# A change to a kernel

A Trainium2 kernel in raw Bass. Each change is traced through the code before it is run; then its result is given, and at the end why.

## The inputs

From the reference program:

~~~python
D_MODEL = 2048
BATCH = 1
SEQ = 512
DEPTH = 1
CHUNK = 64
W_A = D_MODEL // 2
W_B = D_MODEL // 2
D_MIX = W_A + W_B
H_A = 8
D_K = W_A // H_A
D_V = W_A // H_A
CONV_WIDTH = 31
N_IN = 4 * W_A + 3 * W_B
EPS = 1e-6
LB_FLOOR = 1e-30
kernel_name = "hgrn2_conformer_hybrid_trunk"
_drawn_inputs = setup_inputs
def setup_inputs(seed: int = 0) -> dict:
    key = jax.random.key(seed)
    ks = jax.random.split(key, 12)
    f32 = jnp.float32
    x = jax.random.normal(ks[0], (BATCH, SEQ, D_MODEL), f32)
    pre_norm_g = 1.0 + 0.05 * jax.random.normal(ks[1], (DEPTH, D_MODEL), f32)
    post_norm_g = 1.0 + 0.05 * jax.random.normal(ks[2], (DEPTH, D_MODEL), f32)
    w_in = jax.random.normal(ks[3], (DEPTH, D_MODEL, N_IN), f32) * D_MODEL ** -0.5
    lb_logits = 0.5 * jax.random.normal(ks[4], (DEPTH, W_A), f32)
    hg_norm_g = 1.0 + 0.05 * jax.random.normal(ks[5], (DEPTH, D_V), f32)
    dw_kernel = jax.random.normal(ks[6], (DEPTH, CONV_WIDTH, W_B), f32) * CONV_WIDTH ** -0.5
    dw_bias = 0.02 * jax.random.normal(ks[7], (DEPTH, W_B), f32)
    conv_ln_g = 1.0 + 0.05 * jax.random.normal(ks[8], (DEPTH, W_B), f32)
    conv_ln_b = 0.02 * jax.random.normal(ks[9], (DEPTH, W_B), f32)
    w_out = jax.random.normal(ks[10], (DEPTH, D_MIX, D_MODEL), f32) * D_MIX ** -0.5
    return {"x": x, "pre_norm_g": pre_norm_g, "post_norm_g": post_norm_g, "w_in": w_in,
            "lb_logits": lb_logits, "hg_norm_g": hg_norm_g, "dw_kernel": dw_kernel,
            "dw_bias": dw_bias, "conv_ln_g": conv_ln_g, "conv_ln_b": conv_ln_b, "w_out": w_out}
def setup_inputs(seed=0):
    import zlib
    import numpy as np
    out = dict(_drawn_inputs(seed))
    spreads = {}
    factors = {'dw_bias': 3.836, 'conv_ln_g': 2.777, 'conv_ln_b': 7.651}
    for name, (base, spread) in spreads.items():
        noise = np.random.default_rng([zlib.crc32(name.encode()), seed]).standard_normal(out[name].shape)
        drawn = base * np.exp(spread * noise) if base else spread * noise
        out[name] = __import__('jax').numpy.asarray(drawn.astype(out[name].dtype))
    for name, factor in factors.items():
        out[name] = (out[name] * factor).astype(out[name].dtype)
    return out
~~~

## The kernel

This version passes the check below. Parts that the changes do not touch are left out, as marked.

~~~python
from contextlib import ExitStack
import concourse.bass as bass
from concourse import mybir
def build_layer(nc, x, pre_norm_g, post_norm_g, w_in, lb_logits, hg_norm_g, dw_kernel, dw_bias,
                conv_ln_g, conv_ln_b, w_out, out):
    fp32, fp32r, i8 = mybir.dt.float32, mybir.dt.float32r, mybir.dt.int8
    ALU, ACT, AX = mybir.AluOpType, mybir.ActivationFunctionType, mybir.AxisListType
    ds = bass.ds
    P = 128
    _, T, D = x.shape
    W_A = lb_logits.shape[1]
    W_B = dw_bias.shape[1]
    TAPS = dw_kernel.shape[1]
    H = W_A // P
    J = W_B // P
    KT = D // P
    HK = KT // 2
    TT = T // P
    UW = HK * P
    RING = 4
    EPS, LB_FLOOR = 1e-6, 1e-30
    Q_SCALE = float(P) ** -0.5
    LN2_50 = 34.657359027997264
    WARM = 24
    AHEAD = 2
    CONV_T, HEAD_T = 3, 4
    CONV_U, HEAD_U = 2 * CONV_T, 2 * HEAD_T
    N_HEAD = J * CONV_U
    N_OUT = N_HEAD + H * HEAD_U
    CHUNKS = D // 512
    OUT_U = (W_A + W_B) // (2 * P)
    N_END = N_OUT + CHUNKS * OUT_U
    COL_Q, COL_F, COL_V, COL_GA = 0, W_A, 2 * W_A, 3 * W_A
    COL_U, COL_UG, COL_GB = 4 * W_A, 4 * W_A + W_B, 4 * W_A + 2 * W_B
    CONV_COLS = (COL_UG, COL_U)
    HEAD_COLS = (COL_F, COL_Q, COL_GB, COL_GA)
    VW = 2 * P
    VK = UW // VW
    LEVELS = {0: 64, 1: 32, 4: 4}
    MID_K, MID_Q = 2, 3
    WHOLE = 2
    RUN, GROUP = 8, 32
    GROUPS = P // GROUP
    MID_W = [GROUP - RUN * (i + 1) for i in range(3)]
    MID_AT = [GROUPS * sum(MID_W[:i]) for i in range(4)]
    MID = MID_AT[3]
    NEAR = 3 * P // 2
    NEAR_COPIES = 4
    MID_COPIES = 6
    COPIES = NEAR_COPIES + WHOLE + MID_COPIES + 1
    FOUR_MASK, TWO_MASK, NEAR_MASK = MID, MID + P // 2, MID + P
    HALF = T // 2
    PAIRS = [0, 1, 2] + [H // 2 + q for q in range(J // 2)] + [3]
    MIX_AT = [2 * q + r for q in PAIRS for r in range(2)]
    ctx = ExitStack()
    with ctx:
        def sb(name, shape, dt=fp32):
            return ctx.enter_context(nc.sbuf_tensor(name, shape, dt))
        def sems(names):
            return [ctx.enter_context(nc.semaphore(n)) for n in names.split()]
        h_hi = sb("h_hi", [P, KT * T], fp32r)
        h_lo = sb("h_lo", [P, KT * T], fp32r)
        w_raw = sb("w_raw", [P, RING * UW])
        w_hi = sb("w_hi", [P, RING * UW], fp32r)
        w_lo = sb("w_lo", [P, RING * UW], fp32r)
        mix = sb("mix", [P, KT * T])
        gates = sb("gates", [P, J * T])
        work = sb("work", [P, 20 * T + HALF])
        def part(n, k=1):
            return work[:, n * T:(n + k) * T]
        t1, t2, t3, t4 = (part(n) for n in range(4))
# ... lines 72 to 75 left out
        SQ_U = 6
# ... lines 77 to 79 left out
        PADW = TAPS - 1 + T
# ... lines 81 to 83 left out
        gcol = work[:, T:T + KT]
        stage = work[:, 4 * T:4 * T + 3 * P]
        ident = sb("ident", [P, P])
# ... lines 87 to 91 left out
        NPAR = TAPS + 4
        par = sb("par", [P, NPAR * J + 1])
        par3 = par[:, 0:NPAR * J].rearrange("p (n j) -> p n j", j=J)
        HGC = NPAR * J
# ... lines 96 to 100 left out
        ebl = sb("ebl", [P, TT])
        ssq = sb("ssq", [P, TT * CHUNKS])
        rst = sb("rst", [P, 2 * TT])
        epsb = sb("epsb", [P, 1])
        EPSB = epsb[:, 0:1]
        near_mask = mask[:, NEAR_MASK:]
        banks = ctx.enter_context(nc.psum_tensor("banks", [P, 8 * 512], fp32))
        def bank(n, k=1):
            return banks[:, n * 512:(n + k) * 512]
        def x_banks(tt):
            return bank(0, 4) if tt == 1 else bank(4, 4)
        def x_half(tt, half):
            return mix[:, tt * D + half * UW:tt * D + (half + 1) * UW].rearrange("p (k t) -> p k t", t=P)
        def h_half(h, tt, half):
            return h[:, :].rearrange("p (k t) -> p k t", t=T)[:, half * HK:(half + 1) * HK, tt * P:(tt + 1) * P]
        LV0, LV1, XB, OB = bank(4), bank(5), bank(6), bank(7)
        (x_in0, x_in1, x_in2, x_in3, gain_in, par_in, res_in, stored) = sems(
            "x_in0 x_in1 x_in2 x_in3 gain_in par_in res_in stored")
        x_in = [x_in0, x_in1, x_in2, x_in3]
        raw_in = sems("raw_in0 raw_in1 raw_in2 raw_in3")
        (hi_done, lo_done, unit_done) = sems("hi_done lo_done unit_done")
        (pool_c, ident_ready, masks_ready, par_t, par_ready, lb_v, lb_s) = sems(
            "pool_c ident_ready masks_ready par_t par_ready lb_v lb_s")
        (gain_t, gain_col, eps_ready, x_ss, x_rst, x_scaled, x_tr, x_norm, x_hi, x_lo) = sems(
            "gain_t gain_col eps_ready x_ss x_rst x_scaled x_tr x_norm x_hi x_lo")
        (ug_s, ug_taken, glu_ready, u_taken, gb_taken, tap_ready, tap_done, ysum_done) = sems(
            "ug_s ug_taken glu_ready u_taken gb_taken tap_ready tap_done ysum_done")
        (mean_done, cen_done, csq_done, vacc_done, var_done, lnr_s) = sems(
            "mean_done cen_done csq_done vacc_done var_done lnr_s")
        (ln_x, ln_v, ln_s, ln_sig) = sems("ln_x ln_v ln_s ln_sig")
        (gate_taken, gate_s, gate_ls, gate_sig, gate_ready) = sems(
            "gate_taken gate_s gate_ls gate_sig gate_ready")
        (hc_ready, f_s, f_v, f_la, key_ready, q_taken, v_taken) = sems(
            "hc_ready f_s f_v f_la key_ready q_taken v_taken")
# ... lines 135 to 143 left out
        def cut(t, m, odd):
            return t.rearrange("p (g two m) -> p g two m", two=2, m=m)[:, :, odd, :]
        def mid(t, i, blocks=TT):
            t = t.rearrange("p (c x) -> p c x", c=blocks)[:, :, MID_AT[i]:MID_AT[i + 1]]
            return t.rearrange("p c (g w) -> p c g w", g=GROUPS)
        def after(t, i, blocks=TT):
            return t.rearrange("p (c g x) -> p c g x", c=blocks, g=GROUPS)[:, :, :, RUN * (i + 1):]
        def runs(t, m):
            return t.rearrange("p (g m) -> p g m", m=m)
        def every_block(m, blocks=TT):
            return m.rearrange("p (one t) -> p one t", one=1).broadcast_to([P, blocks, m.shape[1]])
        def out_parts(tt):
            w = 512 if tt == TT - 1 else D
            return [(a, a + w) for a in range(0, D, w)]
        def run_pairs(m):
            return [(2 * m * r, m * r) for r in range(P // (2 * m))]
        def held(eng, value):
            return value if isinstance(value, int) else eng.to_reg(value)
        @block.sync
        def _(sp):
            def load_unit(n, slot, src, width):
                sp.dma_start(w_raw[:, slot * UW:(slot + 1) * UW].rearrange("p (k c) -> p k c", c=width),
                             src.rearrange("(k p) c -> p k c", p=P)).then_inc(raw_in[slot], 16)
            def in_unit(n, slot, half, col):
                load_unit(n, slot, w_in[0, half * UW:(half + 1) * UW, ds(col, P)], P)
            def conv_loads(i, first=False):
                for r in range(2):
                    for s in range(CONV_U):
                        m = CONV_U * r + s
                        n = 2 * CONV_U * i + m
                        if first and m == 2:
                            x_load(2)
                            x_load(3)
                        if first and m == RING:
                            par_loads()
                        if not (first and m < RING):
                            cut_before = held(sp, n - RING + 1)
                            sp.wait_ge(raw_in[m % RING], 16)
                            sp.wait_ge(lo_done, cut_before)
                        if s < 4:
                            in_unit(n, m % RING, s % 2, CONV_COLS[s // 2] + (2 * i + r) * P)
                        else:
                            k = VK * (2 * r + s - 4)
                            load_unit(n, m % RING, w_in[0, k * P:(k + VK) * P, ds(COL_V + i * VW, VW)], VW)
            def x_load(tt):
                sp.dma_start(mix[:, tt * D:(tt + 1) * D], x[0, tt * P:(tt + 1) * P, :]).then_inc(x_in[tt], 16)
            def par_loads():
                dwr = dw_kernel[0].rearrange("w (j c) -> (w j) c", c=P)
                R1 = TAPS * J - P
                sp.dma_start(stage[:, 0:P], dwr[0:P, :]).then_inc(par_in, 16)
                sp.dma_start(stage[0:R1, P:2 * P], dwr[P:TAPS * J, :]).then_inc(par_in, 16)
                sp.dma_start(stage[R1:R1 + J, P:2 * P], dw_bias[0].rearrange("(j c) -> j c", c=P)).then_inc(par_in, 16)
                for n, v in enumerate((conv_ln_g, conv_ln_b, lb_logits)):
                    sp.dma_start(stage[n * J:(n + 1) * J, 2 * P:3 * P], v[0].rearrange("(j c) -> j c", c=P)).then_inc(par_in, 16)
                sp.dma_start(stage[3 * J:3 * J + 1, 2 * P:3 * P], hg_norm_g).then_inc(par_in, 16)
            x_load(0)
            x_load(1)
# ... lines 201 to 203 left out
            with sp.Fori(0, H) as h:
                for u in range(HEAD_U):
                    n = N_HEAD + HEAD_U * h + u
                    cut_before = held(sp, n - RING + 1)
                    sp.wait_ge(raw_in[u % RING], 16)
                    sp.wait_ge(lo_done, cut_before)
                    in_unit(n, u % RING, u % 2, HEAD_COLS[u // 2] + h * P)
            with sp.Fori(0, CHUNKS) as c:
                for s in range(OUT_U):
                    n = N_OUT + OUT_U * c + s
                    cut_before = held(sp, n - RING + 1)
                    sp.wait_ge(raw_in[s % RING], 16)
                    sp.wait_ge(lo_done, cut_before)
                    load_unit(n, s % RING, w_out[0, 2 * P * PAIRS[s]:2 * P * (PAIRS[s] + 1), ds(c * 512, 512)], 512)
            parts = 0
            for tt in range(TT):
                for a, b in out_parts(tt):
                    parts += 1
                    sp.wait_ge(y_out, parts)
                    sp.dma_start(out[0, tt * P:(tt + 1) * P, a:b], mix[:, tt * D + a:tt * D + b]).then_inc(stored, 16)
            sp.wait_ge(stored, 16 * parts)
        @block.gpsimd
        def _(pool):
            g = nc.gpsimd
            count = [0]
            def link(ins):
                count[0] += 1
                ins.then_inc(pool_c, 1)
                pool.wait_ge(pool_c, count[0])
            link(g.memset(ones[:], 1.0))
            link(g.memset(ident[:], 1.0))
            g.affine_select(out=ident[:], in_=ident[:], pattern=[[-1, P]], compare_op=ALU.is_equal,
                            fill=0.0, base=0, channel_multiplier=1).then_inc(ident_ready, 1)
            link(g.memset(mask[:], 1))
            def lo_unit(n, s):
                pool.wait_ge(hi_done, n + 1)
                a = slice(s * UW, (s + 1) * UW)
                g.tensor_tensor(w_lo[:, a], w_raw[:, a], w_hi[:, a].bitcast(fp32), ALU.subtract).then_inc(lo_done, 1)
            def mask_step(n, second):
                if n < 3:
                    w = mask[:, MID_AT[n]:MID_AT[n + 1]].rearrange("p (g w) -> p g w", g=GROUPS)
                    first, then = [[-GROUP, GROUPS], [0, MID_W[n]]], [[GROUP, GROUPS], [0, MID_W[n]]]
                    low, base = -RUN * n, RUN * (n + 1) - 1
                elif n < 5:
                    m, at = ((4, FOUR_MASK), (2, TWO_MASK))[n - 3]
                    w = mask[:, at:at + P // 2].rearrange("p (g m) -> p g m", m=m)
                    first, then = [[-2 * m, P // (2 * m)], [0, m]], [[2 * m, P // (2 * m)], [0, m]]
                    low, base = 0, m - 1
                else:
                    w = near_mask.rearrange("p (g m) -> p g m", m=2)
                    first, then = [[-2, P // 2], [0, 2]], [[2, P // 2], [1, 2]]
                    low, base = 0, 0
                if not second:
                    return g.affine_select(out=w, in_=w, pattern=first, compare_op=ALU.is_ge, fill=0.0, base=low,
                                           channel_multiplier=1)
                return g.affine_select(out=w, in_=w, pattern=then, compare_op=ALU.is_ge, fill=0.0, base=base,
                                       channel_multiplier=-1)
            PEEL = 3
            for n in range(PEEL * RING):
                lo_unit(n, n % RING)
                if 4 <= n < 10:
                    link(mask_step(n - 4, False))
                    link(mask_step(n - 4, True))
            g.memset(probs, 0.0).then_inc(masks_ready, 1)
            with pool.Fori(PEEL, N_END // RING) as i:
                for s in range(RING):
                    lo_unit(RING * i + s, s)
        @block.scalar
        def _(act):
            A = nc.scalar.activation
            def hi_unit(n, slot, q, first=False, squares=None):
                act.wait_ge(raw_in[slot], 16 * (q + 1))
                if squares is not None:
                    act.wait_ge(norm_done, squares)
                if not first:
                    act.wait_ge(unit_done, n - RING + 1)
                a = slice(slot * UW, (slot + 1) * UW)
                A(w_hi[:, a], w_raw[:, a], ACT.Copy).then_inc(hi_done, 1)
            def softplus_of_abs(src, tmp, sem, base):
                A(tmp, src, ACT.Abs).then_inc(sem, 1)
                act.wait_ge(sem, base + 1)
                A(tmp, tmp, ACT.Exp, scale=-1.0).then_inc(sem, 1)
                act.wait_ge(sem, base + 2)
                A(tmp, tmp, ACT.Ln, bias=1.0).then_inc(sem, 1)
            nc.scalar.preload_act_table_set("natural_log_exp_and_others")
            act.dma_start(grow, pre_norm_g[0].rearrange("(k c) -> k c", c=P)).then_inc(gain_in, 16)
            def x_stats(tt):
                act.wait_ge(x_in[tt], 16)
                A(gates[:, 0:D], mix[:, tt * D:(tt + 1) * D], ACT.Square, accum_out=ssq[:, tt:tt + 1]).then_inc(x_ss, 1)
                act.wait_ge(x_ss, 2 * tt + 1)
                A(rst[:, tt:tt + 1], ssq[:, tt:tt + 1], ACT.Ln, scale=1.0 / D, bias=EPSB).then_inc(x_ss, 1)
                act.wait_ge(x_ss, 2 * tt + 2)
                A(rst[:, tt:tt + 1], rst[:, tt:tt + 1], ACT.Exp, scale=-0.5).then_inc(x_rst, 1)
            def x_hi_part(tt, half):
                act.wait_ge(x_norm, 2 * tt + half + 1)
                A(h_half(h_hi, tt, half), x_half(tt, half), ACT.Copy).then_inc(x_hi, 1)
            act.wait_ge(eps_ready, 1)
            x_stats(0)
            x_stats(1)
            hi_unit(0, 0, 0, first=True)
            x_hi_part(0, 0)
            hi_unit(1, 1, 0, first=True)
            x_hi_part(0, 1)
            x_hi_part(1, 0)
            x_hi_part(1, 1)
            x_stats(2)
            hi_unit(2, 2, 0, first=True)
            x_stats(3)
            hi_unit(3, 3, 0, first=True)
            for tt in (2, 3):
                x_hi_part(tt, 0)
                x_hi_part(tt, 1)
            act.wait_ge(lb_v, 1)
            A(lbw[:, 0:H], lbw[:, 0:H], ACT.Exp).then_inc(lb_s, 1)
            act.wait_ge(lb_v, 5)
            A(lbp[:, 0:H], lbw[:, H:2 * H], ACT.Ln, scale=-1.0, bias=1.0).then_inc(lb_s, 1)
            A(lbw[:, 3 * H:4 * H], lbw[:, 2 * H:3 * H], ACT.Ln).then_inc(lb_s, 1)
            def take_v(i):
                act.wait_ge(unit_done, 2 * CONV_U * (i + 1))
                A(mix[:, ds(2 * i * T, 2 * T)].rearrange("p (a c k) -> p c a k", a=2, k=P),
                  bank(4, TT).rearrange("p (c n) -> p c n", n=512)[:, :, 0:VW].rearrange("p c (a k) -> p c a k", k=P), ACT.Copy).then_inc(v_taken, 1)
            def conv_channel(i, r, first):
                j = 2 * i + r
# ... lines 327 to 345 left out
            def ln_square(j):
                act.wait_ge(cen_done, J)
                if j >= 2:
                    act.wait_ge(vacc_done, j - 1)
                A((t1, t2)[j % 2], mix[:, (H + j) * T:(H + j + 1) * T], ACT.Square).then_inc(csq_done, 1)
            def ln_rstd():
                act.wait_ge(var_done, 1)
                A(lnr, bank(3), ACT.Ln, scale=1.0 / W_B, bias=EPSB).then_inc(lnr_s, 1)
                act.wait_ge(lnr_s, 1)
                A(lnr, lnr, ACT.Exp, scale=-0.5).then_inc(lnr_s, 1)
            def ln_tile(j, s):
                if s == 0:
                    act.wait_ge(gb_taken, j + 1)
                    act.wait_ge(ln_v, 7 * j + 2)
                    A(t3, t1, ACT.Abs).then_inc(ln_s, 1)
                    A(t4, gates[:, ds(j * T, T)], ACT.Abs).then_inc(ln_s, 1)
                    act.wait_ge(ln_s, 4 * j + 2)
                    A(part(2, 2), part(2, 2), ACT.Exp, scale=-1.0).then_inc(ln_s, 1)
                    act.wait_ge(ln_s, 4 * j + 3)
                    A(part(2, 2), part(2, 2), ACT.Ln, bias=1.0).then_inc(ln_s, 1)
                if s == 1:
                    act.wait_ge(ln_v, 7 * j + 5)
                    A(t3, t3, ACT.Exp).then_inc(ln_sig, 1)
            def own(h, u, first):
                base = N_HEAD + HEAD_U * h
                if u == 2:
                    act.wait_ge(unit_done, base + 2)
                    if not first:
                        act.wait_ge(head_done, h - 1) if not isinstance(h, int) or h > 1 else None
                    softplus_of_abs(bank(0), t1, f_s, 3 * h)
                if u == 3:
                    act.wait_ge(f_v, 8 * h + 2)
                    if not first:
                        act.wait_ge(kdec_ready, h)
                        act.wait_ge(qdec_ready, h)
                    A(key, t3, ACT.Exp, scale=-1.0, bias=hcur[:, 0:1]).then_inc(key_ready, 1)
                    A(t1, t2, ACT.Abs, bias=hcur[:, 2:3]).then_inc(f_la, 1)
                    act.wait_ge(f_la, 3 * h + 1)
                    A(t1, t1, ACT.Exp, scale=-1.0).then_inc(f_la, 1)
# ... lines 385 to 448 left out
            def head_step(h, u, q0, squares=None):
                base = N_HEAD + HEAD_U * h
                hi_unit(base + u + AHEAD, (u + AHEAD) % RING, q0 + (u + AHEAD) // RING,
                        squares=squares if u == SQ_U + 1 else None)
# ... lines 453 to 460 left out
            def head_rest(h, first):
                for u in range(HEAD_U):
                    head_step(h, u, N_HEAD // RING + 2 * h, squares=h)
                    if first and u == 0:
                        ln_rstd()
                    late(h - 1, u, first)
                    own(h, u, False)
                    if u in (4, 5):
                        ln_tile(h - 1, u - 4)
# ... lines 470 to 472 left out
            def mix_hi(at):
                m = MIX_AT[at]
                act.wait_ge(unit_done, N_OUT - 1 if at < HK else N_OUT)
                if m < H:
                    act.wait_ge(head_done, m + 1)
                else:
                    act.wait_ge(ln_v, 7 * (m - H + 1))
                A(h_hi[:, at * T:(at + 1) * T], mix[:, m * T:(m + 1) * T], ACT.Copy).then_inc(mhi_done, 1)
            def take_sq(c, tt):
                if c < CHUNKS - 1:
                    act.wait_ge(y_taken, TT * c + tt + 1)
                else:
                    act.wait_ge(y_mm, (TT - 1) * c + tt + 1)
                if c:
                    act.wait_ge(y_sq, TT * (c - 1) + tt + 1)
                A(part(tt), bank(4 * (c % 2) + tt), ACT.Square, accum_out=ssq[:, tt * CHUNKS + c:tt * CHUNKS + c + 1]).then_inc(y_sq, 1)
            def out_hi(c, s):
                n = N_OUT + OUT_U * c + s + AHEAD
                if n < N_END:
                    hi_unit(n, n % RING, n // RING)
            for at in range(6):
                mix_hi(at)
            for s in range(OUT_U):
# ... lines 496 to 504 left out
                if s == 5:
                    act.dma_start(gates[:, 0:D], post_norm_g[0].partition_broadcast(P)).then_inc(gain_in, 16)
            for c in range(1, CHUNKS):
                for s in range(OUT_U):
                    out_hi(c, s)
                    if c == 1 and s == 0:
                        act.wait_ge(mlo_done, KT)
                        for tt in range(TT):
                            act.dma_start(work[:, 4 * T + tt * D:4 * T + (tt + 1) * D], x[0, tt * P:(tt + 1) * P, :]).then_inc(res_in, 16)
                    if s in (1, 2):
                        take_sq(c - 1, 2 * s - 2)
                        take_sq(c - 1, 2 * s - 1)
            for tt in range(TT):
                take_sq(CHUNKS - 1, tt)
                act.wait_ge(y_ssum, tt + 1)
                A(rst[:, tt:tt + 1], rst[:, TT + tt:TT + tt + 1], ACT.Ln, scale=1.0 / D, bias=EPSB).then_inc(y_rs, 1)
                act.wait_ge(y_rs, 2 * tt + 1)
                A(rst[:, tt:tt + 1], rst[:, tt:tt + 1], ACT.Exp, scale=-0.5).then_inc(y_rs, 1)
        @block.vector
        def _(dve):
            V = nc.vector
            V.memset(epsb[:], EPS).then_inc(eps_ready, 1)
            V.memset(apad[0][:, 0:TAPS - 1], 0.0)
            V.memset(apad[1][:, 0:TAPS - 1], 0.0)
            def x_scale(tt):
                dve.wait_ge(x_rst, tt + 1)
                for half in range(2):
                    a = mix[:, tt * D + half * UW:tt * D + (half + 1) * UW]
                    V.tensor_scalar(a, a, rst[:, tt:tt + 1], None, ALU.mult).then_inc(x_scaled, 1)
            def x_gain(tt, half):
                dve.wait_ge(x_tr, 2 * tt + half + 1)
                g = gcol[:, half * HK:(half + 1) * HK].rearrange("p (k one) -> p k one", one=1)
                V.tensor_tensor(x_half(tt, half),
                                x_banks(tt)[:, half * UW:(half + 1) * UW].rearrange("p (k t) -> p k t", t=P),
                                g.broadcast_to([P, HK, P]), ALU.mult).then_inc(x_norm, 1)
            def x_lo_part(tt, half):
                dve.wait_ge(x_hi, 2 * tt + half + 1)
                V.tensor_tensor(h_half(h_lo, tt, half), x_half(tt, half), h_half(h_hi, tt, half).bitcast(fp32),
                                ALU.subtract).then_inc(x_lo, 1)
            dve.wait_ge(ident_ready, 1)
            V.tensor_copy(ones_r[:, :], ones[:, :])
            dve.wait_ge(gain_t, 1)
            V.tensor_copy(gcol, bank(0)[:, 0:KT]).then_inc(gain_col, 1)
            dve.wait_ge(gain_col, 1)
            x_scale(0)
            x_gain(0, 0)
            x_scale(1)
            x_gain(0, 1)
            x_gain(1, 0)
            x_gain(1, 1)
            for half in range(2):
                x_lo_part(0, half)
                x_lo_part(1, half)
            x_scale(2)
            x_scale(3)
            for tt in (2, 3):
                x_gain(tt, 0)
                x_gain(tt, 1)
                x_lo_part(tt, 0)
                x_lo_part(tt, 1)
            dve.wait_ge(par_t, 1)
            V.tensor_copy(par[:, :], bank(2)[:, 0:NPAR * J + 1]).then_inc(par_ready, 1)
            dve.wait_ge(par_ready, 1)
            lgt = par3[:, TAPS + 3, :]
            V.tensor_tensor(lbw[:, 0:H], lgt, lgt, ALU.subtract).then_inc(lb_v, 1)
            dve.wait_ge(lb_s, 1)
            V.reciprocal(lbw[:, H:2 * H], lbw[:, 0:H]).then_inc(lb_v, 1)
            dve.wait_ge(lb_v, 2)
            V.tensor_tensor(lbw[:, 0:H], lbw[:, 0:H], lbw[:, H:2 * H], ALU.mult).then_inc(lb_v, 1)
            dve.wait_ge(lb_v, 3)
            V.tensor_tensor(lbw[:, H:2 * H], lbw[:, 0:H], lbw[:, 0:H], ALU.subtract).then_inc(lb_v, 1)
            dve.wait_ge(lb_v, 4)
            V.tensor_scalar(lbw[:, 2 * H:3 * H], lbw[:, H:2 * H], LB_FLOOR, 2.0 ** 50, ALU.max, ALU.mult).then_inc(lb_v, 1)
            dve.wait_ge(lb_s, 3)
            V.tensor_scalar(lbp[:, H:2 * H], lbw[:, 3 * H:4 * H], LN2_50, None, ALU.subtract).then_inc(lb_v, 1)
            dve.wait_ge(lb_v, 6)
            V.tensor_tensor(lbp[:, 2 * H:3 * H], lbp[:, 0:H], lbp[:, H:2 * H], ALU.subtract).then_inc(lb_v, 1)
            def conv_taps(j, r, a, b):
                acc = bank(2 + r)
                tp = tap[:, r * (TAPS + 1):(r + 1) * (TAPS + 1)]
                for w in range(a, b):
                    src = apad[r][:, w:w + T]
                    if w == 0:
                        V.tensor_scalar(acc, src, tp[:, 0:1], tp[:, TAPS:TAPS + 1], ALU.mult, ALU.add).then_inc(tap_done, 1)
                    else:
                        dve.wait_ge(tap_done, TAPS * j + w)
                        dst = acc if w < TAPS - 1 else mix[:, ds((H + j) * T, T)]
                        V.scalar_tensor_tensor(dst, src, tp[:, w:w + 1], acc, ALU.mult, ALU.add).then_inc(tap_done, 1)
            def add_to_sum(j, first):
                dve.wait_ge(tap_done, TAPS * (j + 1))
                y = mix[:, ds((H + j) * T, T)]
                if first:
                    V.tensor_copy(lnr, y).then_inc(ysum_done, 1)
                else:
                    dve.wait_ge(ysum_done, j)
                    V.tensor_tensor(lnr, lnr, y, ALU.add).then_inc(ysum_done, 1)
            def finish_conv(j, r, s, first):
                a, b = ((11, 17), (17, 23), (23, 27), (27, TAPS))[s]
                conv_taps(j, r, a, b)
                if s == 3:
                    add_to_sum(j, first)
            def conv_channel(j, r, first, second):
                for s in range(CONV_U):
                    if s == 2:
                        dve.wait_ge(ug_s, 3 * (j + 1))
                        V.scalar_tensor_tensor(glu, bank(0), 0.0, glu, ALU.min, ALU.subtract).then_inc(ug_taken, 1)
                    if s < 4 and not first:
                        finish_conv(j - 1, 1 - r, s, second)
                    if s == 4:
                        dve.wait_ge(glu_ready, j + 1)
                        dve.wait_ge(unit_done, CONV_U * j + 4)
                        V.tensor_tensor(apad[r][:, TAPS - 1:], bank(1), glu, ALU.mult).then_inc(u_taken, 1)
                        V.tensor_copy(tap[:, r * (TAPS + 1):(r + 1) * (TAPS + 1)], par3[:, 0:TAPS + 1, j]).then_inc(tap_ready, 1)
                        dve.wait_ge(u_taken, j + 1)
# ... lines 619 to 627 left out
            def centre():
                dve.wait_ge(mean_done, 1)
                for j in range(J):
                    y = mix[:, (H + j) * T:(H + j + 1) * T]
                    V.scalar_tensor_tensor(y, bank(2), -1.0 / W_B, y, ALU.mult, ALU.add).then_inc(cen_done, 1)
            def add_squares(j0, j1):
                for j in range(j0, j1):
                    dve.wait_ge(csq_done, j + 1)
                    sq = (t1, t2)[j % 2]
                    if j:
                        dve.wait_ge(vacc_done, j)
                        V.tensor_tensor(t3, t3, sq, ALU.add).then_inc(vacc_done, 1)
                    else:
                        V.tensor_copy(t3, sq).then_inc(vacc_done, 1)
# ... lines 642 to 728 left out
            def level_times(h, a, b, odd, what):
                for n in range(a, b):
                    dve.wait_ge(lev_e, 8 * h + n + 1)
                    if n in LEVELS:
                        m = LEVELS[n]
                        V.tensor_tensor(cut(lev[n], m, odd), cut(lev[n], m, odd), cut(what, m, odd), ALU.mult)
                    elif n == MID_K and not odd:
                        V.tensor_tensor(lev[n], lev[n], what, ALU.mult)
                    elif n == MID_Q and odd:
                        for i in range(3):
                            V.tensor_tensor(mid(lev[n], i), mid(lev[n], i), after(what, i), ALU.mult)
# ... lines 740 to 778 left out
            def late(g, u, first, last=False):
# ... lines 780 to 805 left out
                if u == SQ_U and not last:
                    dve.wait_ge(osq_hi, g + 1)
                    V.tensor_tensor(sq_lo, t4, sq_hi.bitcast(fp32), ALU.subtract).then_inc(osq_done, 1)
                if u == 7:
                    dve.wait_ge(rs_s, 2 * (g + 1))
                    V.tensor_tensor(t1, OB, t1, ALU.mult).then_inc(on_done, 1)
                    dve.wait_ge(on_done, g + 1)
                    dve.wait_ge(gate_ready, g + 1)
                    V.scalar_tensor_tensor(mix[:, ds(g * T, T)], t1, par[:, HGC:HGC + 1], sgate, ALU.mult, ALU.mult).then_inc(head_done, 1)
            for u in range(HEAD_U):
                if u < 4:
# ... lines 817 to 823 left out
            def head_rest(h, first):
                for u in range(HEAD_U):
                    late(h - 1, u, first)
                    if u in (4, 5, 6):
                        ln_tile(h - 1, u - 4, first)
                    own(h, u, False)
# ... lines 830 to 832 left out
            def mix_lo(at):
                m = MIX_AT[at]
                dve.wait_ge(mhi_done, at + 1)
                a = slice(at * T, (at + 1) * T)
                V.tensor_tensor(h_lo[:, a], mix[:, m * T:(m + 1) * T], h_hi[:, a].bitcast(fp32), ALU.subtract).then_inc(mlo_done, 1)
            def take_y(c, tt):
                if c == CHUNKS - 1:
                    dve.wait_ge(y_sq, TT * c + tt + 1)
                elif tt < TT - 1:
                    dve.wait_ge(y_mm, (TT - 1) * c + tt + 1)
                else:
                    dve.wait_ge(unit_done, N_OUT + OUT_U * (c + 1))
                V.tensor_tensor(mix[:, tt * D + c * 512:tt * D + (c + 1) * 512], bank(4 * (c % 2) + tt),
                                gates[:, c * 512:(c + 1) * 512], ALU.mult).then_inc(y_taken, 1)
            for at in range(6):
                mix_lo(at)
            for s in range(OUT_U):
# ... lines 850 to 852 left out
                for at in {1: (6, 7, 8, 9), 2: (10, 11), 3: (12,), 5: (13, 14), 7: (15,)}.get(s, ()):
                    mix_lo(at)
            dve.wait_ge(gain_in, 32)
            for c in range(CHUNKS - 1):
                for tt in range(TT):
                    take_y(c, tt)
            dve.wait_ge(res_in, 16 * TT)
            for tt in range(TT):
                dve.wait_ge(y_sq, TT * (CHUNKS - 1) + tt + 1)
                V.tensor_reduce(rst[:, TT + tt:TT + tt + 1], ssq[:, tt * CHUNKS:(tt + 1) * CHUNKS], AX.X, ALU.add).then_inc(y_ssum, 1)
                take_y(CHUNKS - 1, tt)
                dve.wait_ge(y_rs, 2 * (tt + 1))
                dve.wait_ge(y_taken, TT * (CHUNKS - 1) + tt + 1)
                for a, b in out_parts(tt):
                    y = mix[:, tt * D + a:tt * D + b]
                    V.scalar_tensor_tensor(y, y, rst[:, tt:tt + 1], work[:, 4 * T + tt * D + a:4 * T + tt * D + b],
                                           ALU.mult, ALU.add).then_inc(y_out, 1)
        @block.tensor
        def _(pe):
            mm = nc.tensor.matmul
            pe.wait_ge(ident_ready, 1)
            for _ in range(WARM):
                nc.tensor.transpose(OB[:, 0:P], ident[:, :], ident[:, :])
            pe.wait_ge(gain_in, 16)
            nc.tensor.transpose(bank(0)[:, 0:KT], grow, ident[0:KT, 0:KT]).then_inc(gain_t, 1)
            def x_transposes(tt, read):
                if read:
                    pe.wait_ge(x_norm, read)
                for k in range(KT):
                    if k % HK == 0:
                        pe.wait_ge(x_scaled, 2 * tt + k // HK + 1)
                    ins = nc.tensor.transpose(x_banks(tt)[:, k * P:(k + 1) * P],
                                              mix[:, tt * D + k * P:tt * D + (k + 1) * P], ident[:, :])
                    if k % HK == HK - 1:
                        ins.then_inc(x_tr, 1)
            def project_half(n, th):
                b, half = n // 2, n % 2
                v = slice(th * T // 2, (th + 1) * T // 2)
                pe.wait_ge(x_hi, 4 * th + half + 3)
                pe.wait_ge(lo_done, n + 1)
                for lo in range(2):
                    if lo:
                        pe.wait_ge(x_lo, 2 * half + 2 if th == 0 else 2 * TT)
                    for k in range(HK):
                        kt = half * HK + k
                        wh = w_hi[:, n * UW + k * P:n * UW + (k + 1) * P]
                        wl = w_lo[:, n * UW + k * P:n * UW + (k + 1) * P]
                        hh, hl = h_hi[:, kt * T:(kt + 1) * T][:, v], h_lo[:, kt * T:(kt + 1) * T][:, v]
                        if lo:
                            ins = mm(bank(b)[:, v], wh, hl, start=False, stop=kt == KT - 1)
                        else:
                            mm(bank(b)[:, v], wh, hh, start=kt == 0, stop=False)
                            mm(bank(b)[:, v], wl, hh, start=False, stop=False)
                if th:
                    ins.then_inc(unit_done, 1)
            x_transposes(0, 0)
            pe.wait_ge(gain_col, 1)
            x_transposes(1, 0)
            pe.wait_ge(x_norm, 4)
            project_half(0, 0)
            project_half(1, 0)
            x_transposes(2, 2)
            project_half(2, 0)
            x_transposes(3, 6)
            pe.wait_ge(par_in, 16 * 7)
            last = 3 * J + 1
            nc.tensor.transpose(bank(2)[:, 0:P], stage[:, 0:P], ident[:, :])
            nc.tensor.transpose(bank(2)[:, P:2 * P], stage[:, P:2 * P], ident[:, :])
            nc.tensor.transpose(bank(2)[:, 2 * P:2 * P + last], stage[0:last, 2 * P:3 * P], ident[0:last, 0:last]).then_inc(par_t, 1)
            project_half(3, 0)
            for n in range(RING):
                project_half(n, 1)
            def project(n, slot, half, b):
                pe.wait_ge(lo_done, n + 1)
                for k in range(HK):
                    kt = half * HK + k
                    wh = w_hi[:, slot * UW + k * P:slot * UW + (k + 1) * P]
                    wl = w_lo[:, slot * UW + k * P:slot * UW + (k + 1) * P]
                    hh, hl = h_hi[:, kt * T:(kt + 1) * T], h_lo[:, kt * T:(kt + 1) * T]
                    mm(bank(b), wh, hh, start=kt == 0, stop=False)
                    mm(bank(b), wh, hl, start=False, stop=False)
                    ins = mm(bank(b), wl, hh, start=False, stop=kt == KT - 1)
                ins.then_inc(unit_done, 1)
            def project_values(n, slot, vu):
                pe.wait_ge(lo_done, n + 1)
                for tt in range(TT):
                    o = bank(4 + tt)[:, 0:VW]
                    for k in range(VK):
                        a = slice((VK * vu + k) * T + tt * P, (VK * vu + k) * T + (tt + 1) * P)
                        w = slice(slot * UW + k * VW, slot * UW + (k + 1) * VW)
                        mm(o, h_hi[:, a], w_hi[:, w], start=vu == 0 and k == 0, stop=False)
                        mm(o, h_hi[:, a], w_lo[:, w], start=False, stop=False)
                        ins = mm(o, h_lo[:, a], w_hi[:, w], start=False, stop=vu == 3 and k == VK - 1)
                ins.then_inc(unit_done, 1)
# ... lines 947 to 1053 left out
            def out_products(c, s, tt):
                for k in range(2):
                    a = slice((2 * s + k) * T + tt * P, (2 * s + k) * T + (tt + 1) * P)
                    w = slice((s % RING) * UW + k * 512, (s % RING) * UW + (k + 1) * 512)
                    o = bank(4 * (c % 2) + tt)
                    mm(o, h_hi[:, a], w_hi[:, w], start=s == 0 and k == 0, stop=False)
                    mm(o, h_hi[:, a], w_lo[:, w], start=False, stop=False)
                    ins = mm(o, h_lo[:, a], w_hi[:, w], start=False, stop=s == OUT_U - 1 and k == 1)
                return ins
# ... lines 1063 to 1088 left out
_INS = ["x", "pre_norm_g", "post_norm_g", "w_in", "lb_logits", "hg_norm_g", "dw_kernel", "dw_bias",
        "conv_ln_g", "conv_ln_b", "w_out"]
def kernel(**inputs):
# ... lines 1092 to 1096 left out
    for name in _INS:
        a = np.ascontiguousarray(inputs[name])
        arrays[f"in_{name}"] = a
        args.append(nc.dram_tensor(f"in_{name}", a.shape, mybir.dt.from_np(a.dtype), kind="ExternalInput").ap())
    shape = inputs["x"].shape
    args.append(nc.dram_tensor("out_y", shape, mybir.dt.float32, kind="ExternalOutput").ap())
# ... lines 1103 to 1106 left out
~~~

## The check

Each version is built for the chip and then run in the instruction-level simulator with its race detector on. The run must end, and the outputs must be finite and agree with the reference within bounds. A version can fail by a data race, a semaphore race, a deadlock, NaN or inf, wrong values, a read of memory that it has not written, or a refusal by the build. The simulator fills memory that was never written with NaN and refuses most reads of bytes that still belong to an earlier tile.

## Change 1, to the kernel above

~~~diff
--- before.py
+++ after.py
@@ -107,22 +107,20 @@
         banks = ctx.enter_context(nc.psum_tensor("banks", [P, 8 * 512], fp32))
         def bank(n, k=1):
             return banks[:, n * 512:(n + k) * 512]
-        def x_banks(tt):
-            return bank(0, 4) if tt == 1 else bank(4, 4)
-        def x_half(tt, half):
-            return mix[:, tt * D + half * UW:tt * D + (half + 1) * UW].rearrange("p (k t) -> p k t", t=P)
-        def h_half(h, tt, half):
-            return h[:, :].rearrange("p (k t) -> p k t", t=T)[:, half * HK:(half + 1) * HK, tt * P:(tt + 1) * P]
+        def x_pair(th, k):
+            n = k // 2 if th == 0 else 2 + (k // 2) % 6
+            return bank(n)[:, (k % 2) * 2 * P:(k % 2 + 1) * 2 * P]
+        def h_pair(h, th, k):
+            return h[:, k * T + th * 2 * P:k * T + (th + 1) * 2 * P]
         LV0, LV1, XB, OB = bank(4), bank(5), bank(6), bank(7)
-        (x_in0, x_in1, x_in2, x_in3, gain_in, par_in, res_in, stored) = sems(
-            "x_in0 x_in1 x_in2 x_in3 gain_in par_in res_in stored")
-        x_in = [x_in0, x_in1, x_in2, x_in3]
+        (gain_in, par_in, res_in, stored) = sems("gain_in par_in res_in stored")
+        x_in = sems("x_in0a x_in0b x_in1a x_in1b x_in2 x_in3")
         raw_in = sems("raw_in0 raw_in1 raw_in2 raw_in3")
         (hi_done, lo_done, unit_done) = sems("hi_done lo_done unit_done")
         (pool_c, ident_ready, masks_ready, par_t, par_ready, lb_v, lb_s) = sems(
             "pool_c ident_ready masks_ready par_t par_ready lb_v lb_s")
-        (gain_t, gain_col, eps_ready, x_ss, x_rst, x_scaled, x_tr, x_norm, x_hi, x_lo) = sems(
-            "gain_t gain_col eps_ready x_ss x_rst x_scaled x_tr x_norm x_hi x_lo")
+        (gain_t, gain_col, eps_ready, x_ss, x_rst, x_scaled, x_tr, x_hi, x_lo, x_sq, x_ln) = sems(
+            "gain_t gain_col eps_ready x_ss x_rst x_scaled x_tr x_hi x_lo x_sq x_ln")
         (ug_s, ug_taken, glu_ready, u_taken, gb_taken, tap_ready, tap_done, ysum_done) = sems(
             "ug_s ug_taken glu_ready u_taken gb_taken tap_ready tap_done ysum_done")
         (mean_done, cen_done, csq_done, vacc_done, var_done, lnr_s) = sems(
@@ -157,6 +155,8 @@
             return [(a, a + w) for a in range(0, D, w)]
         def run_pairs(m):
             return [(2 * m * r, m * r) for r in range(P // (2 * m))]
+        def x_tr_count(th, k):
+            return k // 4 + 1 if th == 0 else KT // 4 + k // 4 + 1
         def held(eng, value):
             return value if isinstance(value, int) else eng.to_reg(value)
         @block.sync
@@ -173,6 +173,7 @@
                         n = 2 * CONV_U * i + m
                         if first and m == 2:
                             x_load(2)
+                        if first and m == 3:
                             x_load(3)
                         if first and m == RING:
                             par_loads()
@@ -186,7 +187,12 @@
                             k = VK * (2 * r + s - 4)
                             load_unit(n, m % RING, w_in[0, k * P:(k + VK) * P, ds(COL_V + i * VW, VW)], VW)
             def x_load(tt):
-                sp.dma_start(mix[:, tt * D:(tt + 1) * D], x[0, tt * P:(tt + 1) * P, :]).then_inc(x_in[tt], 16)
+                if tt < 2:
+                    for half in range(2):
+                        a, b = half * UW, (half + 1) * UW
+                        sp.dma_start(mix[:, tt * D + a:tt * D + b], x[0, tt * P:(tt + 1) * P, a:b]).then_inc(x_in[2 * tt + half], 16)
+                else:
+                    sp.dma_start(mix[:, tt * D:(tt + 1) * D], x[0, tt * P:(tt + 1) * P, :]).then_inc(x_in[2 + tt], 16)
             def par_loads():
                 dwr = dw_kernel[0].rearrange("w (j c) -> (w j) c", c=P)
                 R1 = TAPS * J - P
@@ -287,32 +293,41 @@
                 A(tmp, tmp, ACT.Ln, bias=1.0).then_inc(sem, 1)
             nc.scalar.preload_act_table_set("natural_log_exp_and_others")
             act.dma_start(grow, pre_norm_g[0].rearrange("(k c) -> k c", c=P)).then_inc(gain_in, 16)
-            def x_stats(tt):
-                act.wait_ge(x_in[tt], 16)
-                A(gates[:, 0:D], mix[:, tt * D:(tt + 1) * D], ACT.Square, accum_out=ssq[:, tt:tt + 1]).then_inc(x_ss, 1)
-                act.wait_ge(x_ss, 2 * tt + 1)
-                A(rst[:, tt:tt + 1], ssq[:, tt:tt + 1], ACT.Ln, scale=1.0 / D, bias=EPSB).then_inc(x_ss, 1)
-                act.wait_ge(x_ss, 2 * tt + 2)
+            def x_root(tt):
+                act.wait_ge(x_ss, tt + 1)
+                A(rst[:, tt:tt + 1], ssq[:, tt:tt + 1], ACT.Ln, scale=1.0 / D, bias=EPSB).then_inc(x_ln, 1)
+                act.wait_ge(x_ln, tt + 1)
                 A(rst[:, tt:tt + 1], rst[:, tt:tt + 1], ACT.Exp, scale=-0.5).then_inc(x_rst, 1)
-            def x_hi_part(tt, half):
-                act.wait_ge(x_norm, 2 * tt + half + 1)
-                A(h_half(h_hi, tt, half), x_half(tt, half), ACT.Copy).then_inc(x_hi, 1)
+            def x_stats_halves(tt):
+                for half in range(2):
+                    act.wait_ge(x_in[2 * tt + half], 16)
+                    A(gates[:, half * UW:(half + 1) * UW], mix[:, tt * D + half * UW:tt * D + (half + 1) * UW], ACT.Square,
+                      accum_out=ssq[:, 4 + 2 * tt + half:5 + 2 * tt + half]).then_inc(x_sq, 1)
+                act.wait_ge(x_sq, 2 * tt + 2)
+                A(ssq[:, tt:tt + 1], ssq[:, 4 + 2 * tt:5 + 2 * tt], ACT.Identity,
+                  bias=ssq[:, 5 + 2 * tt:6 + 2 * tt]).then_inc(x_ss, 1)
+                x_root(tt)
+            def x_hi_part(th, k):
+                act.wait_ge(x_tr, x_tr_count(th, k))
+                A(h_pair(h_hi, th, k), x_pair(th, k), ACT.Copy, scale=gcol[:, k:k + 1]).then_inc(x_hi, 1)
             act.wait_ge(eps_ready, 1)
-            x_stats(0)
-            x_stats(1)
+            x_stats_halves(0)
+            x_stats_halves(1)
             hi_unit(0, 0, 0, first=True)
-            x_hi_part(0, 0)
+            act.wait_ge(gain_col, 1)
+            for k in range(HK):
+                x_hi_part(0, k)
             hi_unit(1, 1, 0, first=True)
-            x_hi_part(0, 1)
-            x_hi_part(1, 0)
-            x_hi_part(1, 1)
-            x_stats(2)
+            for k in range(HK, KT):
+                x_hi_part(0, k)
             hi_unit(2, 2, 0, first=True)
-            x_stats(3)
+            x_root(2)
+            act.wait_ge(x_in[5], 16)
+            A(gates[:, D:2 * D], mix[:, 3 * D:4 * D], ACT.Square, accum_out=ssq[:, 3:4]).then_inc(x_ss, 1)
+            x_root(3)
             hi_unit(3, 3, 0, first=True)
-            for tt in (2, 3):
-                x_hi_part(tt, 0)
-                x_hi_part(tt, 1)
+            for k in range(KT):
+                x_hi_part(1, k)
             act.wait_ge(lb_v, 1)
             A(lbw[:, 0:H], lbw[:, 0:H], ACT.Exp).then_inc(lb_s, 1)
             act.wait_ge(lb_v, 5)
@@ -531,37 +546,26 @@
                 for half in range(2):
                     a = mix[:, tt * D + half * UW:tt * D + (half + 1) * UW]
                     V.tensor_scalar(a, a, rst[:, tt:tt + 1], None, ALU.mult).then_inc(x_scaled, 1)
-            def x_gain(tt, half):
-                dve.wait_ge(x_tr, 2 * tt + half + 1)
-                g = gcol[:, half * HK:(half + 1) * HK].rearrange("p (k one) -> p k one", one=1)
-                V.tensor_tensor(x_half(tt, half),
-                                x_banks(tt)[:, half * UW:(half + 1) * UW].rearrange("p (k t) -> p k t", t=P),
-                                g.broadcast_to([P, HK, P]), ALU.mult).then_inc(x_norm, 1)
-            def x_lo_part(tt, half):
-                dve.wait_ge(x_hi, 2 * tt + half + 1)
-                V.tensor_tensor(h_half(h_lo, tt, half), x_half(tt, half), h_half(h_hi, tt, half).bitcast(fp32),
-                                ALU.subtract).then_inc(x_lo, 1)
+            def x_lo_part(th, k):
+                dve.wait_ge(x_hi, KT * th + k + 1)
+                V.scalar_tensor_tensor(h_pair(h_lo, th, k), x_pair(th, k), gcol[:, k:k + 1], h_pair(h_hi, th, k).bitcast(fp32),
+                                       ALU.mult, ALU.subtract).then_inc(x_lo, 1)
             dve.wait_ge(ident_ready, 1)
             V.tensor_copy(ones_r[:, :], ones[:, :])
             dve.wait_ge(gain_t, 1)
             V.tensor_copy(gcol, bank(0)[:, 0:KT]).then_inc(gain_col, 1)
             dve.wait_ge(gain_col, 1)
             x_scale(0)
-            x_gain(0, 0)
             x_scale(1)
-            x_gain(0, 1)
-            x_gain(1, 0)
-            x_gain(1, 1)
-            for half in range(2):
-                x_lo_part(0, half)
-                x_lo_part(1, half)
+            for k in range(KT):
+                x_lo_part(0, k)
+            dve.wait_ge(x_in[4], 16)
+            V.tensor_tensor_reduce(gates[:, 0:D], mix[:, 2 * D:3 * D], mix[:, 2 * D:3 * D], scale=1.0, scalar=0.0,
+                                   op0=ALU.mult, op1=ALU.add, accum_out=ssq[:, 2:3]).then_inc(x_ss, 1)
             x_scale(2)
             x_scale(3)
-            for tt in (2, 3):
-                x_gain(tt, 0)
-                x_gain(tt, 1)
-                x_lo_part(tt, 0)
-                x_lo_part(tt, 1)
+            for k in range(KT):
+                x_lo_part(1, k)
             dve.wait_ge(par_t, 1)
             V.tensor_copy(par[:, :], bank(2)[:, 0:NPAR * J + 1]).then_inc(par_ready, 1)
             dve.wait_ge(par_ready, 1)
@@ -871,56 +875,64 @@
         def _(pe):
             mm = nc.tensor.matmul
             pe.wait_ge(ident_ready, 1)
-            for _ in range(WARM):
-                nc.tensor.transpose(OB[:, 0:P], ident[:, :], ident[:, :])
+            def keep_warm(n):
+                for _ in range(n):
+                    mm(OB[:, 3 * P:], ident[:, :], ident[:, :], start=True, stop=True)
+            keep_warm(WARM)
             pe.wait_ge(gain_in, 16)
             nc.tensor.transpose(bank(0)[:, 0:KT], grow, ident[0:KT, 0:KT]).then_inc(gain_t, 1)
-            def x_transposes(tt, read):
-                if read:
-                    pe.wait_ge(x_norm, read)
-                for k in range(KT):
+            def x_transposes(th, tt, k0, k1, mark):
+                for k in range(k0, k1):
                     if k % HK == 0:
                         pe.wait_ge(x_scaled, 2 * tt + k // HK + 1)
-                    ins = nc.tensor.transpose(x_banks(tt)[:, k * P:(k + 1) * P],
+                    ins = nc.tensor.transpose(x_pair(th, k)[:, (tt % 2) * P:(tt % 2 + 1) * P],
                                               mix[:, tt * D + k * P:tt * D + (k + 1) * P], ident[:, :])
-                    if k % HK == HK - 1:
+                    if mark and k % 4 == 3:
                         ins.then_inc(x_tr, 1)
             def project_half(n, th):
                 b, half = n // 2, n % 2
                 v = slice(th * T // 2, (th + 1) * T // 2)
-                pe.wait_ge(x_hi, 4 * th + half + 3)
-                pe.wait_ge(lo_done, n + 1)
-                for lo in range(2):
-                    if lo:
-                        pe.wait_ge(x_lo, 2 * half + 2 if th == 0 else 2 * TT)
+                pe.wait_ge(hi_done, n + 1)
+                for part in range(3):
+                    if part == 2:
+                        pe.wait_ge(lo_done, n + 1)
                     for k in range(HK):
                         kt = half * HK + k
-                        wh = w_hi[:, n * UW + k * P:n * UW + (k + 1) * P]
-                        wl = w_lo[:, n * UW + k * P:n * UW + (k + 1) * P]
-                        hh, hl = h_hi[:, kt * T:(kt + 1) * T][:, v], h_lo[:, kt * T:(kt + 1) * T][:, v]
-                        if lo:
-                            ins = mm(bank(b)[:, v], wh, hl, start=False, stop=kt == KT - 1)
-                        else:
-                            mm(bank(b)[:, v], wh, hh, start=kt == 0, stop=False)
-                            mm(bank(b)[:, v], wl, hh, start=False, stop=False)
+                        w = (w_lo if part == 2 else w_hi)[:, n * UW + k * P:n * UW + (k + 1) * P]
+                        h = (h_lo if part == 1 else h_hi)[:, kt * T:(kt + 1) * T][:, v]
+                        if n < 2:
+                            if part == 0:
+                                pe.wait_ge(x_hi, KT * th + kt + 1)
+                            if part == 1:
+                                pe.wait_ge(x_lo, KT * th + kt + 1)
+                        if (n, th, part, k) == (0, 0, 0, 0):
+                            pe.wait_ge(x_lo, 2)
+                        if (n, th, part, k) == (2, 0, 0, 0):
+                            pe.wait_ge(x_lo, 4)
+                        ins = mm(bank(b)[:, v], w, h, start=part == 0 and kt == 0, stop=part == 2 and kt == KT - 1)
                 if th:
                     ins.then_inc(unit_done, 1)
-            x_transposes(0, 0)
             pe.wait_ge(gain_col, 1)
-            x_transposes(1, 0)
-            pe.wait_ge(x_norm, 4)
-            project_half(0, 0)
-            project_half(1, 0)
-            x_transposes(2, 2)
-            project_half(2, 0)
-            x_transposes(3, 6)
+            x_transposes(0, 0, 0, KT, False)
+            keep_warm(WARM // 4)
+            x_transposes(0, 1, 0, KT, True)
+            for n in range(RING):
+                project_half(n, 0)
+            pe.wait_ge(x_lo, KT)
+            for k0 in range(0, 12, 4):
+                x_transposes(1, 2, k0, k0 + 4, False)
+                x_transposes(1, 3, k0, k0 + 4, True)
+            pe.wait_ge(x_lo, KT + 4)
+            x_transposes(1, 2, 12, KT, False)
+            x_transposes(1, 3, 12, KT, True)
+            project_half(0, 1)
             pe.wait_ge(par_in, 16 * 7)
+            pe.wait_ge(x_lo, 2 * KT)
             last = 3 * J + 1
             nc.tensor.transpose(bank(2)[:, 0:P], stage[:, 0:P], ident[:, :])
             nc.tensor.transpose(bank(2)[:, P:2 * P], stage[:, P:2 * P], ident[:, :])
             nc.tensor.transpose(bank(2)[:, 2 * P:2 * P + last], stage[0:last, 2 * P:3 * P], ident[0:last, 0:last]).then_inc(par_t, 1)
-            project_half(3, 0)
-            for n in range(RING):
+            for n in range(1, RING):
                 project_half(n, 1)
             def project(n, slot, half, b):
                 pe.wait_ge(lo_done, n + 1)
~~~

### Trace

1. The diff, hunk by hunk.
 - Helpers: `x_pair` gives 256 columns of a PSUM bank per k, and `h_pair` gives the matching h columns. `x_in` becomes six semaphores, `x_norm` goes, `x_sq` and `x_ln` arrive.
 - `x_tr_count`: thresholds on `x_tr`.
 - SP: tiles 0 and 1 load in halves, and `x_load(3)` moves to m == 3.
 - ACT: half-tile squares into `gates` and `ssq`; `x_hi_part` now reads PSUM with `scale=gcol`.
 - DVE: `x_gain` goes. `x_lo_part` reads PSUM, and the square sum of tile 2 moves here.
 - PE: `keep_warm` on bank 7, paired transposes, and `project_half` in three parts with new waits.

2. Loads. Tiles 0 and 1 increment `x_in[2 * tt + half]`, indices 0 to 3. Tiles 2 and 3 increment `x_in[2 + tt]`, indices 4 and 5. DVE waits on `x_in[4]` and ACT on `x_in[5]`. Each gets one DMA and 16, so no count is shared.

3. Statistics. Accumulators go to `ssq` columns 4, 5 for tile 0 and 6, 7 for tile 1; `ssq` has 16 columns. `act.wait_ge(x_sq, 2 * tt + 2)` asks for 2, then 4, before the Identity adds the pair with a `[P,1]` bias. `x_ln` asks for tt + 1. Can the two writers of `x_ss` mix? ACT makes it 1 and 2. DVE makes the third after `x_scale(1)`, which waits for `x_rst` 2. ACT makes the fourth after `x_root(2)` saw 3. The increments are chained. The scratch is `gates` 0:2048 for tile 2 and 2048:4096 for tile 3, inside 4096 columns; DVE's write there follows ACT's squares through `x_rst`.

4. Operands. `x_hi_part` uses Copy with a pointer scale, and the added `act.wait_ge(gain_col, 1)` covers the `gcol` read. `scalar_tensor_tensor` in `x_lo_part` has one PSUM tensor (`x_pair`) and one SBUF tensor (`h_hi`), within the limit of one PSUM tensor input. Its product rounds like ACT's scaled input, so hi plus lo still gives h. `tensor_tensor_reduce` takes the same SBUF tile twice, so both inputs start in one quadrant. The Trainium skill does not list that builder; nothing printed makes it illegal.

5. Bank map. For th = 0, k = 0, 1 is bank 0, k = 6, 7 is bank 3, and k = 14, 15 is bank 7. Tile 0 takes the first 128 columns of each 256 and tile 1 the second. For th = 1, k = 0 to 11 takes banks 2 to 7 and k = 12 to 15 banks 2 and 3. Does `keep_warm(WARM // 4)` damage data? It writes bank 7 columns 384:512. Tile 0 wrote 0:128 and 256:384 there, and the region written belongs to k = 15 of tile 1, transposed afterwards. `start=True` clears written bits, not data, so the tile 0 data stays.

6. `x_tr`. Marks come at k = 3, 7, 11, 15 of the second tile, giving 1 to 4, then 5 to 8. `x_tr_count(0, 0)` is 1, `(0, 7)` is 2, `(1, 15)` is 8. Each mark finishes two whole banks, so PE is already past a bank when ACT reads it.

7. PE writes against readers. The first matmul into bank 0 has `pe.wait_ge(x_lo, 2)`, which means k = 0 and 1 were read by DVE and, through `x_hi`, by ACT. Bank 1 has `x_lo` 4. Before th = 1 transposes, `x_lo` 16 clears banks 2 to 7. Before k = 12, `x_lo` 20 covers k = 0 to 3, the previous contents of banks 2 and 3. Parameter transposes into bank 2 wait for 32. All hold.

8. Projection. For th = 0, n = 0 waits up to `x_hi` 8 and `x_lo` 8, and n = 1 up to 16 and 16; n = 2 and 3 inherit those. For th = 1, n = 0 waits to 24 and n = 1 to 32. Part 2 waits for `lo_done`. Only n = 0 and n = 2 use `start`, on disjoint column halves whose other half is complete. `unit_done` still rises in order 0 to 3 at th = 1.

9. Could it deadlock? ACT does all 16 `x_hi_part(0, k)` before `x_root(2)`. DVE then finishes 16 lows and the reduction, which releases `x_root(2)`. `x_root(3)` and `hi_unit(3)` follow, which release `project_half(3, 0)`. PE then transposes tiles 2 and 3 after `x_scaled` 5 to 8, and neither scale needs PE. For k = 12, PE needs `x_lo` 20, for which ACT needs only `x_tr` 5. No cycle appears.

10. Do ACT and DVE meet in one bank? ACT issues `x_hi_part(0, 0)` and then `x_hi_part(0, 1)`. Both wait for `x_tr` 1, and both read bank 0, columns 0:256 and 256:512. DVE's `x_lo_part(0, 0)` waits for `dve.wait_ge(x_hi, KT * th + k + 1)`, which is 1. At `x_hi` = 1, ACT is free to read bank 0 for k = 1 while DVE reads bank 0 for k = 0. ACT has no wait on `x_lo` anywhere in that loop. A middle trip is the same: k = 6 on DVE and k = 7 on ACT are both in bank 3. For th = 1, k = 14 and 15 share bank 3.

11. Does another line order them? `x_hi` 1 orders DVE after ACT's first read only. The PE waits of step 7 do not order this pair. DVE can lag at first behind its scales, yet `x_lo_part(0, 0)` is still unordered with `x_hi_part(0, 1)`. The Trainium skill (PSUM) says two different engines on one bank and quadrant at once raise a collision, ScalarE read with VectorE read included, even at disjoint columns, and that the reads mostly return wrong data.

12. Is such a pair ordered elsewhere? Before the change, ACT's `x_hi_part` read SBUF `mix`, so only DVE read these banks. In the output stage `take_sq` waits for `y_taken` in early chunks and `take_y` waits for `y_sq` in the last, so two pure readers of one bank are serialized in both directions. The new prologue lacks that. Whether the detector reports two reads is not shown by any printed line, and that is the remaining doubt.

13. Weighing. Counts, lifetimes, written bits and progress close. The one open place is ACT's `x_hi_part(th, k + 1)` beside DVE's `x_lo_part(th, k)` for even k. It is unordered and likely to overlap in many trips. If the detector applies the bank rule to reads, that comes first, as a bank conflict. If it wants a write in the pair, the version passes. The forecast leans narrowly to the conflict.

Verdict before the run: it fails with a data race (chance of passing: 46 in 100).

### Result

The version failed with a data race.

~~~text
PsumBankConflict: PSUM bank conflict (core 0): DVE READ(banks) and the earlier Activation READ(banks) both use PSUM bank 0, partitions 0-31, and nothing orders them: the earlier instruction is Activation instruction #14 and engine DVE is only synchronized with Activation instructions through #13.
Prior Instruction I-509 : ACT Activation wait:S[x_tr]>=1 out=[dt.float32r@h_hi_set+512:[[8192, 128], [1, 256]]] in=[dt.float32@banks_set+256:[[4096, 128], [1, 256]], 0, dt.float32@work_set+513:[[10496, 128], [1, 1]], 0] func=ActivationFunctionType.Copy  update:S[x_hi]++1
Current Instruction I-1434 : DVE TensorScalarPtr wait:S[x_hi]>=1 out=[dt.float32r@h_lo_set:[[8192, 128], [1, 256]]] in=[dt.float32@banks_set:[[4096, 128], [1, 256]], dt.float32@work_set+512:[[10496, 128], [1, 1]], dt.float32@h_hi_set:[[8192, 128], [1, 256]]] op0=AluOpType.mult reverse0=False op1=AluOpType.subtract reverse1=False apply_transpose=False is_tensor_scalar_addr=False is_scalar_tensor_tensor=True is_tensor_tensor_scan=False negate_second_output=False  update:S[x_lo]++1
~~~

## Trying a fix

Step 10 found it: DVE's `x_lo_part(0, 0)`, released at `x_hi` 1 (Activation #13), reads bank 0 beside Activation #14, `x_hi_part(0, 1)`, at `banks_set+256`. The repair makes DVE wait for both ACT reads of each bank, in both `th` passes.

~~~diff
--- before.py
+++ after.py
@@ -548,5 +548,5 @@
                     V.tensor_scalar(a, a, rst[:, tt:tt + 1], None, ALU.mult).then_inc(x_scaled, 1)
             def x_lo_part(th, k):
-                dve.wait_ge(x_hi, KT * th + k + 1)
+                dve.wait_ge(x_hi, KT * th + 2 * (k // 2) + 2)
                 V.scalar_tensor_tensor(h_pair(h_lo, th, k), x_pair(th, k), gcol[:, k:k + 1], h_pair(h_hi, th, k).bitcast(fp32),
                                        ALU.mult, ALU.subtract).then_inc(x_lo, 1)
~~~

The threshold is now the second `x_hi` of the bank, and ACT moves on to another bank; reuse goes through PE's `x_lo` waits and `x_tr`. Both ACT reads need the same `x_tr` mark, so no cycle arises, and the last threshold is 32, the total. The remaining risk is a later fault hidden by the early stop, such as the new reduction or an overlap in left-out buffers. Chance of passing: 86 in 100.

The patched version passed the check.

The run confirms that waiting for the bank's second `x_hi` closes the conflict in both `th` passes, and that no later fault appears in the simulator; the patched version was not run on a chip. The patch cures the fault. It gives up only the overlap of DVE's even-k read with ACT's odd-k read of the same bank, which is the overlap that the rule forbids. All lines of the change stay but the one wait.

## Why change 1 failed

The rule that decides it is that accesses by two engines to one bank and partition quadrant must be ordered, two reads included. The message shows that the checker applies it, and the Trainium skill's PSUM page states it for the hardware. Before the change only DVE read the transposed `x` from these banks, in `x_gain`, while ACT's `x_hi_part` read `mix` in SBUF.

A chip would likely be harmed too (not run). The PSUM page reports ScalarE read against VectorE read raising the collision, even on disjoint columns, mostly with wrong data.

The trace in hindsight. The verdict before the run was right, though narrowly held. Steps 10 and 11 decided it, and both hold. The doubt in steps 12 and 13, "Whether the detector reports two reads", is settled by the message: it does. Step 13's alternative, "If it wants a write in the pair, the version passes", does not apply. Step 4's remark that nothing printed makes `tensor_tensor_reduce` illegal is borne out by the patched version, which keeps that call and passes. The run showed no second fault behind the first.

To carry over. When a change lets ScalarE and VectorE both read tiles from PSUM, map each tile to its bank and partition quadrants, and check that each access by one engine is ordered, before or after, against every access by the other to the same bank and quadrant, and not only against the access to the same columns.
